# A change to a kernel

A Trainium2 kernel in Tile. Each change is traced through the code before it is run; then its result is given, and at the end why.

## The inputs

From the reference program:

~~~python
D_MODEL = 1024
BATCH = 1
SEQ = 512
DEPTH = 2
DEC_BATCH = 1
DEC_SEQ = 256
PAST_LEN = 128
GRID_W = 64
BLOCK = 128
HEAD_DIM = 64
MIX_WIDTH = D_MODEL
EPS = 1e-6
ROPE_THETA = 10000.0
A_HEADS = 4
A_KV = 2
WINDOW = 128
B_HEADS = 4
B_Q_RANK = 256
B_KV_RANK = 128
B_NOPE = 64
B_ROPE = 32
B_V = 64
C_HEADS = 4
C_KV = 2
D_HEADS = 4
D_QK = 32
D_V = 64
N_ALIBI = A_HEADS + D_HEADS
D_FF = 2816
CONV_W = 3
IN_SIZES = (
    A_HEADS * HEAD_DIM, A_KV * HEAD_DIM, A_KV * HEAD_DIM,
    B_Q_RANK, B_KV_RANK, B_ROPE,
    C_HEADS * HEAD_DIM, C_KV * HEAD_DIM, C_KV * HEAD_DIM,
    D_HEADS * 2 * D_QK, D_HEADS * 2 * D_QK, D_HEADS * D_V,
)
IN_WIDTH = sum(IN_SIZES)
kernel_name = "hybrid_parallel_heads_encoder"
_drawn_inputs = setup_inputs
def setup_inputs(seed: int = 0) -> dict:
    key = jax.random.key(seed)
    ks = jax.random.split(key, 24)
    f32 = jnp.float32
    L = DEPTH
    def nrm(k, shape, scale):
        return jax.random.normal(k, shape, f32) * scale
    def gain(k, shape):
        return 1.0 + 0.05 * jax.random.normal(k, shape, f32)
    return {
        "x_prompt": nrm(ks[0], (BATCH, SEQ, D_MODEL), 1.0),
        "x_sample": nrm(ks[1], (DEC_BATCH, DEC_SEQ, D_MODEL), 1.0),
        "g_attn": gain(ks[2], (L, D_MODEL)),
        "w_in": nrm(ks[3], (L, D_MODEL, IN_WIDTH), D_MODEL ** -0.5),
        "a_sink": nrm(ks[4], (L, A_HEADS), 0.5),
        "b_q_norm": gain(ks[5], (L, B_Q_RANK)),
        "b_w_q_up": nrm(ks[6], (L, B_Q_RANK, B_HEADS * (B_NOPE + B_ROPE)), B_Q_RANK ** -0.5),
        "b_kv_norm": gain(ks[7], (L, B_KV_RANK)),
        "b_w_kv_up": nrm(ks[8], (L, B_KV_RANK, B_HEADS * (B_NOPE + B_V)), B_KV_RANK ** -0.5),
        "c_q_norm": gain(ks[9], (L, HEAD_DIM)),
        "c_k_norm": gain(ks[10], (L, HEAD_DIM)),
        "d_lambda_q1": nrm(ks[11], (L, D_QK), 0.1),
        "d_lambda_k1": nrm(ks[12], (L, D_QK), 0.1),
        "d_lambda_q2": nrm(ks[13], (L, D_QK), 0.1),
        "d_lambda_k2": nrm(ks[14], (L, D_QK), 0.1),
        "d_sub_norm": gain(ks[15], (L, D_V)),
        "w_out": nrm(ks[16], (L, MIX_WIDTH, D_MODEL), MIX_WIDTH ** -0.5),
        "g_ffn": gain(ks[17], (L, D_MODEL)),
        "w_up": nrm(ks[18], (L, D_MODEL, 2 * D_FF), D_MODEL ** -0.5),
        "b_up": nrm(ks[19], (L, 2 * D_FF), 0.02),
        "conv_w": nrm(ks[20], (L, CONV_W, 2 * D_FF), CONV_W ** -0.5),
        "conv_b": nrm(ks[21], (L, 2 * D_FF), 0.02),
        "w_down": nrm(ks[22], (L, D_FF, D_MODEL), D_FF ** -0.5),
        "g_final": gain(ks[23], (D_MODEL,)),
    }
def setup_inputs(seed=0):
    import zlib
    import numpy as np
    out = dict(_drawn_inputs(seed))
    spreads = {}
    factors = {'a_sink': 6.299,
     'b_q_norm': 8.0,
     'b_kv_norm': 7.535,
     'c_q_norm': 8.0,
     'c_k_norm': 8.0,
     'd_lambda_k2': 3.559,
     'b_up': 2.81,
     'conv_b': 2.74}
    for name, (base, spread) in spreads.items():
        noise = np.random.default_rng([zlib.crc32(name.encode()), seed]).standard_normal(out[name].shape)
        drawn = base * np.exp(spread * noise) if base else spread * noise
        out[name] = jnp.asarray(drawn.astype(out[name].dtype))
    for name, factor in factors.items():
        out[name] = (out[name] * factor).astype(out[name].dtype)
    return out
~~~

## The kernel

This version passes the check below. Parts that the changes do not touch are left out, as marked.

~~~python
import math
from contextlib import ExitStack
import numpy as np
import concourse.bass as bass
from concourse import mybir
from concourse._compat import with_exitstack
F32 = mybir.dt.float32
F32R = mybir.dt.float32r
AF = mybir.ActivationFunctionType
ALU = mybir.AluOpType
AX = mybir.AxisListType
PSUM = bass.MemoryType.PSUM
DRAM = bass.MemoryType.DRAM
P = 128
L = 2
KT = 8
TP, TS = 512, 256
T = TP + TS
NT = T // P
SEQ = ((0, TP), (TP, TS))
FT = 22
EPS = 1e-6
NEG = -1.0e30
CHUNKS = ((0, 8), (8, 15), (15, 22))
TILES = {
    "bckv": 768, "bcq0": 512, "bcq1": 640, "ak": 256, "aq0": 0, "aq1": 128,
    "ck": 1184, "cq0": 928, "cq1": 1056, "dk0": 1696, "dq0": 1440, "dk1": 1824, "dq1": 1568,
}
TNAMES = list(TILES)
G_ATTN, G_FFN, BQN, BKVN, CQN, CKN, DSUB, SINK, LAM, BUP, CONVW, CONVB = (
    0, 8, 16, 18, 19, 20, 21, 22, 26, 154, 198, 330)
NPAR = 374
C_ID, C_BLK, C_ONE, C_DQS, C_AT, C_DT, C_KC, C_KS = 0, 128, 130, 131, 133, 517, 1413, 1541
NCON = 1669
WO_PARTS = ((6, 7), (0, 1, 4, 5, 2, 3))
WO_AT = [sum(len(q) for q in WO_PARTS[:i]) for i in range(len(WO_PARTS))]
RING, TMP_BUFS, P_BUFS, PT_BUFS, GH_BUFS = 32, 3, 9, 2, 9
MQ, W_BUFS = 0, 4
LAST_M = 4
WARM = (18, 0)
WSPLIT = 512
HOLD, HOLD_Y = 6, 3
ENG = {"xl": "pdd", "wl": "p", "ul": "ppd", "ssA": "p", "ssB": "ppd", "ssC": "ppd", "ssD": "p", "rot": "p",
       "rot2": "d", "cq": "d", "bl": "dpp", "ql": "p", "olD": "p", "ol": "pdd", "olz": "pd", "acc": "ddp",
       "rbc": "d", "pl": "d", "cmb": "d"}
WHOLD, DHOLD = (1, 3), (6, 7)
PLAN = """
dk0.s dq0.s dk1.s dk0.p dq0.p dq1.p dq1.s vd.0 1D0p vd.s ropec 1D0s 1D1p vd.1 1D1s 2D0p 2D0s
dk1.p 1D2p 2D1p 1D2s vac.s vac.0 ak.s 2D1s 1D3p ak.p aq0.p cv6.s 2D2p 2D2s 1A0p vac.1 aq0.s 1D3s
2D3p 1A0s 1A1p 1A1s aq1.p ck.s aq1.s cq0.s 1A2p 2A0p 1A2s 2A0s cq0.p 2A1p 2D3s 1A3s 1A3p ck.p
2A2p 2A3s cq1.p 1C0p 2A2s latkv.p 2C0p 1C0s cv0.p 2A1s cq1.s 1C1p latkv.s latq.s 2C0s 2A3p
# ... lines 52 to 58 left out
def encoder(ctx: ExitStack, tc, a, y):
# ... lines 60 to 62 left out
    cp = ctx.enter_context(tc.tile_pool(name="cp", bufs=1))
    rp = ctx.enter_context(tc.tile_pool(name="rp", bufs=RING))
    wp = ctx.enter_context(tc.tile_pool(name="wp", bufs=W_BUFS))
    pp = ctx.enter_context(tc.tile_pool(name="pp", bufs=2))
    ps = ctx.enter_context(tc.tile_pool(name="ps", bufs=1, space=PSUM))
    dp = ctx.enter_context(tc.tile_pool(name="dp", bufs=1, space=DRAM))
    con = cp.tile([P, NCON], F32, name="con")
    ident = con[:, C_ID:C_ID + P]
    mhalf = cp.tile([P, 12], F32, name="mhalf")
    pool.memset(mhalf, -0.5)
    def bank(tag, bufs):
        return ps.tile([P, 512], F32, tag=tag, bufs=bufs, name=tag)
    def b_mm():
        return bank("mm", 2)
    def b_sc():
        return bank("sc", 2)
    def b_pt():
        return bank("pt", 2)
    def b_o():
        return bank("o", 1)
    def b_r():
        return bank("r", 1)
    def slot(nm, dtype=F32R):
        return rp.tile([P, T], dtype, tag="t", name=nm)
    def tmp(nm="tmp"):
        return pp.tile([P, T], F32, tag="tmp", bufs=TMP_BUFS, name=nm)
    def behind(later, earlier):
        tc.add_manual_dep(later.ins, earlier.ins.name,
                          mybir.DependencyInfo(mybir.DependencyClass.NoSync, mybir.DependencyReason.DATA),
                          reason="issue order")
    turn = {}
    def eng(nm):
        i = turn[nm] = turn.get(nm, -1) + 1
        return {"d": dve, "p": pool, "a": act}[ENG[nm][i % len(ENG[nm])]]
    def lo(eng, out, src, hi):
        eng.tensor_tensor(out, src, hi.bitcast(F32), op=ALU.subtract)
    def weights(src, n):
        raw = wp.tile([P, 1024], F32, tag="wraw", bufs=2, name="wraw")
        nc.sync.dma_start(out=raw[:, :n], in_=src)
        h = wp.tile([P, 1024], F32R, tag="wh", name="wh")
        l = wp.tile([P, 1024], F32R, tag="wl", name="wl")
        act.activation(h[:, :n], raw[:, :n], AF.Copy)
        for c in range(0, n, WSPLIT):
            sl = slice(c, min(c + WSPLIT, n))
            lo(eng("wl"), l[:, sl], raw[:, sl], h[:, sl])
        return h, l
    def small_weights(src, n):
        raw = wp.tile([P, 1024], F32, tag="wraw", bufs=2, name="uraw")
        nc.sync.dma_start(out=raw[:, :n], in_=src)
        h = wp.tile([P, 256], F32R, tag="uh", bufs=2, name="uh")
        l = wp.tile([P, 256], F32R, tag="ul", bufs=2, name="ul")
        act.activation(h[:, :n], raw[:, :n], AF.Copy)
        lo(eng("ul"), l[:, :n], raw[:, :n], h[:, :n])
        return h, l
    def move(out, in_):
        mq.dma_start(out=out.bitcast(F32), in_=in_.bitcast(F32))
    def acc3(out, terms):
        first = None
        for i, ((ah, al), (bh, bl)) in enumerate(terms):
            m = pe.matmul(out, ah, bh, start=i == 0, stop=False)
            first = first or m
            pe.matmul(out, ah, bl, start=False, stop=False)
            pe.matmul(out, al, bh, start=False, stop=i == len(terms) - 1)
        return first
    def rstd(sqs, n, ncol, dim, banks=None):
        nt = n // P
        b1, b2 = banks or (b_r, b_r)
        s = b1()
        rhs = con[:, C_ONE:C_ONE + 1] if ncol == 1 else con[:, C_BLK:C_BLK + 2]
        for t in range(nt):
            for i, sq in enumerate(sqs):
                m1 = pe.matmul(s[:, t * ncol:(t + 1) * ncol], sq[:, t * P:(t + 1) * P], rhs,
                               start=i == 0, stop=i == len(sqs) - 1)
        r = pp.tile([P, 8], F32, tag="rst", bufs=4, name="rst")
        m = nt * ncol
        m3 = dve.tensor_scalar(r[:, :m], s[:, :m], 1.0 / dim, EPS, op0=ALU.mult, op1=ALU.add)
        pool.tensor_tensor(r[:, :m], r[:, :m], mhalf[:, :m], op=ALU.pow)
        out = b2()
        if ncol > 1:
            w = tmp("rbc")
            wide = w[:, :n].rearrange("p (c d) -> p c d", c=m)
            src = r[:, :m].unsqueeze(2).to_broadcast([P, m, P // ncol])
            e = eng("rbc")
            if e is act:
                act.activation(wide, src, AF.Copy)
            else:
                e.tensor_copy(wide, src)
        for t in range(nt):
            src = w[:, t * P:(t + 1) * P] if ncol > 1 else r[:, t:t + 1].to_broadcast([P, P])
            m2 = pe.transpose(out[:, t * P:(t + 1) * P], src, ident)
        marks[:] = [m1, m2, m3]
        return out
    marks = []
    sums = {}
    normed = []
    def xsquare(x, k, si):
        off, n = SEQ[si]
        sl = slice(off, off + n)
        if "acc" not in sums:
            sums["acc"] = pp.tile([P, T], F32, tag="acc", bufs=1, name="acc")
        acc = sums["acc"]
        if si not in sums:
            sums[si] = [acc[:, sl]]
            act.activation(acc[:, sl], x[k][:, sl], AF.Square)
        else:
            sq = pp.tile([P, TP], F32, tag="ot", bufs=3, name="sq")
            act.activation(sq[:, :n], x[k][:, sl], AF.Square)
            i = eng("acc").tensor_tensor(acc[:, sl], acc[:, sl], sq[:, :n], op=ALU.add)
            if si == 0 and normed and k >= normed[0]:
                behind(i, normed[1])
    def xstat(si):
        r = rstd(sums.pop(si), SEQ[si][1], 1, KT * P, (b_r, b_sc))
        if not (0 in sums or 1 in sums):
            sums.clear()
            normed.clear()
        return r
    def xnorm(x, si, g, xh, xl, r=None, hold=None):
        off, n = SEQ[si]
        sl = slice(off, off + n)
        r = r or xstat(si)
        for k in range(KT):
            t = tmp("xt") if xh else slot("y", F32)
            i = dve.scalar_tensor_tensor(t[:, :n], x[k][:, sl], g[:, k:k + 1], r[:, :n], op0=ALU.mult, op1=ALU.mult)
            if hold and k >= hold[0]:
                behind(i, hold[1])
            if xh is None:
                nc.sync.dma_start(out=y[:, k * T + off:k * T + off + n], in_=t[:, :n])
            else:
                act.activation(xh[k][:, sl], t[:, :n], AF.Copy)
                lo(eng("xl"), xl[k][:, sl], t[:, :n], xh[k][:, sl])
        if si == 1:
            normed[:] = [HOLD, i]
    def pair_tiles(nm):
        h = [slot(f"{nm}h{k}") for k in range(KT)]
        l = [slot(f"{nm}l{k}") for k in range(KT)]
        return h, l
    def attention(l, x, par, sm, xin, loads, ready):
        lam_init = 0.8 - 0.6 * math.exp(-0.3 * l)
        def small(nm, n):
            return pp.tile([P, n], F32, tag=nm, bufs=1, name=nm)
        nsink = small("nsink", 4)
        dve.tensor_scalar(nsink, par[:, SINK:SINK + 4], -1.0, None, op0=ALU.mult)
        lam = small("lam", 2)
        lt = small("lt", 32)
        for i in range(2):
            c = LAM + 64 * i
            dve.tensor_tensor_reduce(lt, par[:, c:c + 32], par[:, c + 32:c + 64], 1.0, 0.0,
                                     ALU.mult, ALU.add, accum_out=lam[:, i:i + 1])
        act.activation(lam, lam, AF.Exp)
        nlam = small("nlam", 1)
        dve.tensor_scalar(nlam, lam[:, 1:2], -lam_init, None, op0=ALU.add)
        dve.tensor_tensor(nlam, nlam, lam[:, 0:1], op=ALU.subtract)
        gsub = small("gsub", 1)
        dve.tensor_scalar(gsub, par[:, DSUB:DSUB + 1], 1.0 - lam_init, None, op0=ALU.mult)
        gcq = small("gcq", 1)
        dve.tensor_scalar(gcq, par[:, CQN:CQN + 1], 0.125, None, op0=ALU.mult)
        xh, xl = xin if xin else pair_tiles("x")
        g = par[:, G_ATTN:G_ATTN + KT]
        wcache = {}
        def wt(nm):
            if nm not in wcache:
                wcache[nm] = weights(a["w_in"][l, TNAMES.index(nm)], 1024)
            return wcache[nm]
        def proj(nm, si):
            h, lw = wt(nm)
            off, n = SEQ[si]
            out = b_mm()
            acc3(out[:, :n], [((h[:, k * P:(k + 1) * P], lw[:, k * P:(k + 1) * P]),
                               (xh[k][:, off:off + n], xl[k][:, off:off + n])) for k in range(KT)])
            return out
        def nat_weights(src, w):
            parts = []
            for k0, k1 in ((0, 3), (3, 6), (6, 8)) if w > 256 else ((0, 4), (4, 8)):
                parts.append((k0, weights(src[:, k0 * w:k1 * w], (k1 - k0) * w)))
            def at(k):
                k0, (h, lw) = [q for q in parts if q[0] <= k][-1]
                c = (k - k0) * w
                return h[:, c:c + w], lw[:, c:c + w]
            return at
        def nat(at, w, t):
            out = b_mm()
            sl = slice(t * P, (t + 1) * P)
            acc3(out[:, :w], [((xh[k][:, sl], xl[k][:, sl]), at(k)) for k in range(KT)])
            return out
        def v_split(vs, t, src):
            for i, v in enumerate(vs):
                s = src[:, 128 * i:128 * i + 128].rearrange("p (h d) -> p h d", h=2)
                act.activation(v[:, t, :, 0:64], s, AF.Copy)
                dve.tensor_tensor(v[:, t, :, 64:128], s, v[:, t, :, 0:64].bitcast(F32), op=ALU.subtract)
        def new_v1(nm):
            return [sm.tile([P, NT, 2, P], F32R, tag="v", bufs=4, name=nm)]
        def new_v(nm):
            return new_v1(nm + "0") + new_v1(nm + "1")
        def p_tile():
            return sm.tile([P, 512], F32, tag="p", bufs=P_BUFS, name="p")
        def stat(nm):
            return pp.tile([P, 4], F32, tag=nm, bufs=6, name=nm)
        def scale_rows(nm, t, r):
            e = eng(nm)
            if e is act:
                act.activation(t, t, AF.Copy, scale=r)
            else:
                e.tensor_scalar(t, t, r, 1.0, op0=ALU.mult, op1=ALU.mult)
        def turned(pt, w):
            ph = sm.tile([P, 512], F32R, tag="ph", bufs=PT_BUFS, name="ph")
            pl = sm.tile([P, 512], F32R, tag="pl", bufs=PT_BUFS, name="pl")
            act.activation(ph[:, :w], pt[:, :w], AF.Copy)
            if eng("pl") is dve:
                lo(dve, pl[:, :w], pt[:, :w], ph[:, :w])
            else:
                act.activation(pl[:, :w].bitcast(F32), pt[:, :w], AF.Copy)
                lo(pool, pl[:, :w], pl[:, :w].bitcast(F32), ph[:, :w])
            return ph, pl
        def pv(vt, hv, j, dst, si, probs):
            off, n = SEQ[si]
            nt = n // P
            o = b_o()
            if si == 0:
                done = 0
                for kt in range(nt):
                    qs = [i for i in range(nt) if probs[i][1] <= kt * P < probs[i][1] + probs[i][2]]
                    c0, w = qs[0] * P, len(qs) * P
                    pt = b_pt()
                    for e, i in enumerate(qs):
                        c = kt * P - probs[i][1]
                        pe.transpose(pt[:, e * P:(e + 1) * P], probs[i][0][:, c:c + P], ident)
                    parts = turned(pt, w)
                    lhs = vt[:, kt, hv, :]
                    c1 = c0 + w
                    for b, e in ((c0, min(done, c1)), (max(c0, done), c1)):
                        if e > b:
                            for q, part in enumerate(parts):
                                pe.matmul(o[:, b:e], lhs, part[:, b - c0:e - c0], start=kt == 0 and q == 0,
                                          stop=kt == nt - 1 and q == 1)
                    done = max(done, c1)
            else:
                pt = b_pt()
                for kt in range(nt):
                    for i in range(nt):
                        c = kt * n + i * P
                        pe.transpose(pt[:, c:c + P], probs[i][0][:, kt * P:(kt + 1) * P], ident)
                parts = turned(pt, 512)
                for kt in range(nt):
                    for q, part in enumerate(parts):
                        pe.matmul(o[:, :n], vt[:, off // P + kt, hv, :], part[:, kt * n:(kt + 1) * n],
                                  start=kt == 0 and q == 0, stop=kt == nt - 1 and q == 1)
            ot = pp.tile([P, TP], F32, tag="ot", bufs=3, name="ot")
            a0, b0 = (0, 64) if j == 0 else (64, 0)
            act.activation(ot[a0:a0 + 64, :n], o[b0:b0 + 64, :n], AF.Copy)
            dve.tensor_tensor(dst[a0:a0 + 64, off:off + n], o[a0:a0 + 64, :n], ot[a0:a0 + 64, :n], op=ALU.add)
        def score(out, mms, q0, k0, n):
            for i, (q, k) in enumerate(mms):
                pe.matmul(out, q[:, q0:q0 + P], k[:, k0:k0 + n], start=i == 0, stop=i == len(mms) - 1)
        def plain(nm, mms, si):
# ... lines 317 to 342 left out
            return probs
        def biased(jobs, escale, sink=None):
            mx, nm, s = stat("mx"), stat("nm"), stat("s")
            m = len(jobs)
# ... lines 347 to 360 left out
        def out_tile(m):
            if m not in o32:
                o32[m] = slot(f"o{m}", F32)
            return o32[m]
        a_q, a_k = {}, {}
        def halves(j):
            return slice(64 * j, 64 * j + 64), slice(64 - 64 * j, 128 - 64 * j)
        def dup_k(dst, j):
            r, q = halves(j)
            for t in dst:
                move(t[q, :], t[r, :])
        def a_proj_q(t, si, src):
            off, n = SEQ[si]
            sl = slice(off, off + n)
            for j in range(2):
                h = 2 * t + j
                if h not in a_q:
                    a_q[h] = slot(f"aq{h}")
                r, q = halves(j)
                scale = 0.125 * 2.0 ** (h + 1)
                act.activation(a_q[h][r, sl], src[r, :n], AF.Copy, scale=scale)
                dve.scalar_tensor_tensor(a_q[h][q, sl], src[r, :n], scale, a_q[h][r, sl].bitcast(F32),
                                         op0=ALU.mult, op1=ALU.subtract)
        def split_k(store, nm, si, src):
            off, n = SEQ[si]
            for j in range(2):
                first = j not in store
                if first:
                    store[j] = (slot(f"{nm}h{j}"), slot(f"{nm}l{j}"))
                r, _ = halves(j)
                kh, kl = store[j]
                act.activation(kh[r, off:off + n], src[r, :n], AF.Copy)
                lo(dve, kl[r, off:off + n], src[r, :n], kh[r, off:off + n])
                if not first:
                    dup_k((kh, kl), j)
        def gqa_mms(q, k):
            return [(q, part) for part in k]
        class AHead:
            def __init__(self, h):
                self.h = h
                self.probs = {}
            def prepare(self):
                pass
            def first(self, si):
                h = self.h
                mms = gqa_mms(a_q[h], a_k[h // 2])
# ... lines 407 to 425 left out
            def second(self, si):
                h = self.h
                pv(v_a[0], h // 2, h % 2, out_tile(h // 2), si, self.probs[si])
        c_q, c_k = {}, {}
        rope = {}
        def load_rope(nm):
            t = sm.tile([P, 2, TP], F32, tag="rope", bufs=1, name="rope" + nm)
            nc.sync.dma_start(out=t, in_=a["rope_" + nm].rearrange("p (c t) -> p c t", c=2))
            rope[nm] = t
        SWAP = [(i + 16) % 32 for i in range(32)]
        def rotate(t, tab, n):
            u = tmp("rot")
            dve.stream_shuffle(u[:, :n], t[:, :n], SWAP)
            eng("rot").tensor_tensor(t[:, :n], t[:, :n], tab[:, 0, :n], op=ALU.mult)
            eng("rot2").tensor_tensor(u[:, :n], u[:, :n], tab[:, 1, :n], op=ALU.mult)
            dve.tensor_tensor(t[:, :n], t[:, :n], u[:, :n], op=ALU.add)
        def c_prep(src, n, gain):
            sq, t = tmp("csq"), tmp("ct")
            act.activation(sq[:, :n], src[:, :n], AF.Square)
            act.activation(t[:, :n], src[:, :n], AF.Copy, scale=gain)
            r = rstd([sq], n, 2, 64)
            rotate(t, rope["c"], n)
            dve.tensor_tensor(t[:, :n], t[:, :n], r[:, :n], op=ALU.mult)
            return t
        def c_proj_q(t, si, src):
            off, n = SEQ[si]
            z = c_prep(src, n, gcq)
            for j in range(2):
                h = 2 * t + j
                if h not in c_q:
                    c_q[h] = slot(f"cq{h}")
                r, q = halves(j)
                act.activation(c_q[h][r, off:off + n], z[r, :n], AF.Copy)
                lo(eng("cq"), c_q[h][q, off:off + n], z[r, :n], c_q[h][r, off:off + n])
        def c_proj_k(si, src):
            split_k(c_k, "ck", si, c_prep(src, SEQ[si][1], par[:, CKN:CKN + 1]))
        class CHead:
            def __init__(self, h):
                self.h = h
                self.probs = {}
            def prepare(self):
                pass
            def first(self, si):
                self.probs[si] = plain("ssC", gqa_mms(c_q[self.h], c_k[self.h // 2]), si)
            def second(self, si):
                h = self.h
                pv(v_c[0], h // 2, h % 2, out_tile(4 + h // 2), si, self.probs[si])
        BSC = 96.0 ** -0.5
# ... lines 474 to 491 left out
        def up(w, names, si):
            off, n = SEQ[si]
            out = b_mm()
            wh, wl = w
            terms = []
            for i, nm in enumerate(names):
                h, lw = b_lat[nm]
                c = slice(i * P, (i + 1) * P)
                terms.append(((wh[:, c], wl[:, c]), (h[:, off:off + n], lw[:, off:off + n])))
            acc3(out[:, :n], terms)
            return out
        def up_q(t):
            return small_weights(a["w_qup"][l, t], 256)
        def b_rope_q(si):
            if "q" not in bst:
                bst["q"] = (slot("qrh"), slot("qrl"))
                bst["qw"] = up_q(2)
            qh, ql = bst["q"]
            off, n = SEQ[si]
            src = up(bst["qw"], ("q0", "q1"), si)
            t = tmp("qr")
            act.activation(t[:, :n], src[:, :n], AF.Copy, scale=BSC)
            rotate(t, rope["b"], n)
            act.activation(qh[:, off:off + n], t[:, :n], AF.Copy)
            lo(eng("ql"), ql[:, off:off + n], t[:, :n], qh[:, off:off + n])
        def b_rope_k(kr):
            u = pp.tile([P, NT, 32], F32, tag="kru", bufs=1, name="kru")
# ... lines 519 to 533 left out
            return out
        def b_pair(what, t, si):
            names, scale = (("kv",), 1.0) if what == "k" else (("q0", "q1"), BSC)
            first = (what, t) not in bst
# ... lines 538 to 562 left out
        def b_values(w, t):
            out = b_mm()
            h, lw = b_lat["kv"]
            sl = slice(t * P, (t + 1) * P)
            acc3(out[:, :256], [((h[:, sl], lw[:, sl]), (w[0][:, :256], w[1][:, :256]))])
            v_split(v_b, t, out)
        class BHead:
            def __init__(self, h):
                self.h = h
                self.probs = {}
            def prepare(self):
                pass
            def first(self, si):
                (qh, ql), (kh, kl) = b_st["q", self.h], b_st["k", self.h]
                self.probs[si] = plain("ssB", [(qh[:96, :], kh[:96, :]), (qh[:96, :], kl[:96, :]), (ql[:96, :], kh[:96, :])],
                                       si)
            def second(self, si):
                h = self.h
                pv(v_b[h // 2], h % 2, h % 2, out_tile(2 + h // 2), si, self.probs[si])
        d_hl, d_st = {}, {}
        def d_proj(what, t, si, src):
            off, n = SEQ[si]
            sl = slice(off, off + n)
            first = (what, t) not in d_hl
            if first:
                d_hl[what, t] = (slot("dh"), slot("dl"))
            h, lw = d_hl[what, t]
            if what == "q":
                sc = con[:, C_DQS + t:C_DQS + t + 1]
                act.activation(h[:, sl], src[:, :n], AF.Copy, scale=sc)
                dve.scalar_tensor_tensor(lw[:, sl], src[:, :n], sc, h[:, sl].bitcast(F32),
                                         op0=ALU.mult, op1=ALU.subtract)
                parts = (h, lw, h)
            else:
                act.activation(h[:, sl], src[:, :n], AF.Copy)
                lo(dve, lw[:, sl], src[:, :n], h[:, sl])
                parts = (h, h, lw)
            if not first:
                for j in range(4):
                    st = d_st[what, 4 * t + j] = slot(f"d{what}{4 * t + j}")
                    for i, part in enumerate(parts):
                        move(st[32 * i:32 * i + 32, :], part[32 * j:32 * j + 32, :])
        class DHead:
            def __init__(self, h):
                self.h = h
                self.probs = {}
            def prepare(self):
                self.st = {(what, m): d_st[what, 2 * self.h + m][:96, :] for m in range(2) for what in "qk"}
            def first(self, si):
                h = self.h
                off, n = SEQ[si]
                nt = n // P
                probs = []
                pq = (p_tile(), p_tile()) if si else None
                for g in range(0, nt, 2):
                    jobs = []
                    for m in range(2):
                        for i in (g, g + 1):
                            u = 384 - i * P
                            p = pq[m][:, i * n:(i + 1) * n] if si else p_tile()
                            jobs.append(([(self.st["q", m], self.st["k", m])], off + i * P, off, n, p,
                                         con[:, C_DT + u:C_DT + u + n]))
                    _, s = biased(jobs, 2.0 ** -(5 + h))
                    dve.reciprocal(s, s)
                    dve.tensor_scalar(s[:, 2:4], s[:, 2:4], nlam, None, op0=ALU.mult)
                    for i in range(2):
                        p, p2 = jobs[i][4], jobs[2 + i][4]
                        scale_rows("ssD", p, s[:, i:i + 1])
                        eng("cmb").scalar_tensor_tensor(p, p2, s[:, 2 + i:3 + i], p, op0=ALU.mult, op1=ALU.add)
                        probs.append((p, 0, n))
                self.probs[si] = probs
            def second(self, si):
                h = self.h
                pv(v_d[h // 2], h % 2, h % 2, out_tile(6 + h // 2), si, self.probs[si])
        first = [t for t in PLAN.split() if t.split(".")[0] in TNAMES]
        if not xin:
            xnorm(x, 1, g, xh, xl)
            warm(WARM[1])
            wt(first[0].split(".")[0])
            loads()
        xnorm(x, 0, g, xh, xl)
        if l:
            xd = dp.tile([P, KT * T], F32, tag="xd", bufs=1, name="xd")
            for k in range(KT):
                nc.sync.dma_start(out=xd[:, k * T:(k + 1) * T], in_=x[k])
        else:
            xd = a["x"]
        kr = pp.tile([P, NT, 32], F32, tag="kr", bufs=1, name="kr")
        v_a, v_b, v_c, v_d = [], [], [], []
        nat_w, bst, xn, oh, ol = {}, {}, [], {}, {}
        def values_ac(ts):
            if "ac" not in nat_w:
                nat_w["ac"] = nat_weights(a["w_n1"][l], 288)
                v_a.extend(new_v1("va"))
                v_c.extend(new_v1("vc"))
            for t in ts:
                src = nat(nat_w["ac"], 288, t)
                v_split((v_a[0], v_c[0]), t, src)
                act.activation(kr[:, t, :], src[:, 256:288], AF.Copy)
        def values_d(ts):
            if "d" not in nat_w:
                nat_w["d"] = nat_weights(a["w_n2"][l], 256)
                v_d.extend(new_v("vd"))
            for t in ts:
                v_split(v_d, t, nat(nat_w["d"], 256, t))
        def latent_kv(si):
            b_norm(("kv",), [proj("bckv", si)], par[:, BKVN:BKVN + 1], si)
        def latent_q(si):
            b_norm(("q0", "q1"), [proj("bcq0", si), proj("bcq1", si)], par[:, BQN:BQN + 2], si)
# ... lines 672 to 685 left out
        def values_b(ts):
            if not v_b:
                v_b.extend(new_v("vb"))
                bst["vw"] = small_weights(a["w_kvup"][l][:, 256:512], 256)
            for t in ts:
                b_values(bst["vw"], t)
        def rope_k():
            bst["k"] = b_rope_k(kr)
        def reload():
            for k in range(KT):
                t = slot(f"x{k}", F32)
                nc.sync.dma_start(out=t, in_=xd[:, k * T:(k + 1) * T])
                xn.append(t)
        def wout(part, m, si):
            ks = WO_PARTS[part]
            nk = len(ks)
# ... lines 702 to 720 left out
        def run(nm, fn, *args):
            return lambda si: fn(*args, si, proj(nm, si))
        steps = {
            "ak": run("ak", split_k, a_k, "ak"), "aq0": run("aq0", a_proj_q, 0), "aq1": run("aq1", a_proj_q, 1),
            "ck": run("ck", c_proj_k), "cq0": run("cq0", c_proj_q, 0), "cq1": run("cq1", c_proj_q, 1),
            "dk0": run("dk0", d_proj, "k", 0), "dk1": run("dk1", d_proj, "k", 1),
            "dq0": run("dq0", d_proj, "q", 0), "dq1": run("dq1", d_proj, "q", 1),
            "latkv": latent_kv, "latq": latent_q, "ropeq": b_rope_q,
            "pk0": lambda si: b_pair("k", 0, si), "pk1": lambda si: b_pair("k", 1, si),
            "pq0": lambda si: b_pair("q", 0, si), "pq1": lambda si: b_pair("q", 1, si),
        }
        for m in range(KT):
            steps[f"cv{m}"] = lambda si, m=m: convert(m, si)
            for part in range(len(WO_PARTS) - 1):
                steps[f"w{part}{m}"] = lambda si, part=part, m=m: wout(part, m, si)
        tiles = {"0": (0, 1), "1": (2, 3), "s": (4, 5)}
        values = {"vac": values_ac, "vd": values_d, "vb": values_b}
        whole = {"ropec": lambda: load_rope("c"), "ropeb": lambda: load_rope("b"), "ropek": rope_k, "reload": reload}
        for tok in PLAN.split():
            if tok[0] in "12":
                hd = heads[tok[1:3]]
                si = "ps".index(tok[3])
                if tok[0] == "1":
                    if not hd.probs:
                        hd.prepare()
                    hd.first(si)
                else:
                    hd.second(si)
                continue
            nm, _, si = tok.partition(".")
            if nm in whole:
                whole[nm]()
# ... lines 753 to 759 left out
        for m, si in [(m, si) for m in range(e) for si in (1, 0)] + [(m, si) for si in (1, 0) for m in range(e, KT)]:
# ... lines 761 to 765 left out
    def mlp(l, x, par, mp, u, ready):
        xh, xl = u
        g = par[:, G_FFN:G_FFN + KT]
        xnorm(x, 0, g, xh, xl)
        def upw(col):
            return weights(a["w_up"][l, col], 1024)
        tiles, bufs = {}, {}
        def up(col, si):
            if col not in tiles:
                tiles[col] = upw(col)
                hb = mp.tile([P, T + 3], F32, tag="hb", bufs=3, name="hb")
# ... lines 777 to 786 left out
        def conv(col):
            hb = bufs[col]
            t = mp.tile([P, T + 1], F32, tag="cv", bufs=4, name="cv")
            w = CONVW + 3 * col
            act.activation(t, hb[:, 1:T + 2], AF.Identity, bias=par[:, CONVB + col:CONVB + col + 1],
                           scale=par[:, w + 1:w + 2])
            dve.scalar_tensor_tensor(t, hb[:, 0:T + 1], par[:, w:w + 1], t, op0=ALU.mult, op1=ALU.add)
            dve.scalar_tensor_tensor(t, hb[:, 2:T + 3], par[:, w + 2:w + 3], t, op0=ALU.mult, op1=ALU.add)
            return t
        seq = [(c, 1) for c in (0, FT, 1)] + [(c, 0) for c in (0, FT, 1)] + [(FT + 1, 0), (FT + 1, 1)]
        seq += [(c, si) for i in range(2, FT) for c in (i, FT + i) for si in (0, 1)]
        def ff(i):
# ... lines 799 to 805 left out
            gh = mp.tile([P, T], F32R, tag="gh", bufs=GH_BUFS, name="gh")
# ... lines 807 to 852 left out
    def norm_sample(nm, l, col):
        def go(x):
            h, lw = pair_tiles(nm)
            xnorm(x, 1, par[l][:, col:col + KT], h, lw)
            return h, lw
        return go
    x = [slot(f"x{k}", F32) for k in range(KT)]
    par = {}
    def warm(n):
        if n:
            w = b_mm()
            for _ in range(n):
                pe.matmul(w, zero[:, :P], zero[:, :512], start=True, stop=True)
    def load_par(l):
        par[l] = cp.tile([P, NPAR], F32, tag="par", bufs=1, name="par")
        nc.sync.dma_start(out=par[l], in_=a["par"][l])
    def load_x(si):
        off, n = SEQ[si]
        for k in range(KT):
            nc.sync.dma_start(out=x[k][:, off:off + n], in_=a["x"][:, k * T + off:k * T + off + n])
            xsquare(x, k, si)
    def more_loads():
        load_x(0)
        nc.sync.dma_start(out=con[:, C_AT:], in_=a["con"][:, C_AT:])
    zero = rp.tile([P, 2 * T], mybir.dt.bfloat16, tag="t", name="zero")
    dve.memset(zero, 0.0)
    warm(WARM[0])
    load_x(1)
    nc.sync.dma_start(out=con[:, :C_AT], in_=a["con"][:, :C_AT])
    load_par(0)
    xin = None
    gf = cp.tile([P, KT], F32, name="gf")
    nc.sync.dma_start(out=gf, in_=a["gfin"])
    def next_norm(l):
        def go(x):
            if l == L:
                return [xstat(0)]
            load_par(l)
            return norm_sample("x", l, G_ATTN)(x)
        return go
    for l in range(L):
        with tc.tile_pool(name="at", bufs=1, reuse_waits="tile") as sm:
            x, u = attention(l, x, par[l], sm, xin, more_loads, norm_sample("u", l, G_FFN))
        with tc.tile_pool(name="ml", bufs=1, reuse_waits="tile") as mp:
            xin = mlp(l, x, par[l], mp, u, next_norm(l + 1))
    rs = xstat(1)
    xnorm(x, 0, gf, None, None, xin[0], (HOLD_Y, marks[2]))
    xnorm(x, 1, gf, None, None, rs)
def _constants():
    f = np.float32
    con = np.zeros((P, NCON), f)
# ... lines 904 to 915 left out
    pos = np.arange(TP, dtype=f)
    def cs(ps):
        ang = (ps[:, None] * inv[None, :]).astype(f)
        return np.cos(ang).astype(f), np.sin(ang).astype(f)
# ... lines 920 to 922 left out
    b = np.stack([np.tile(np.concatenate([c, c], 1).T, (4, 1)), np.tile(np.concatenate([-s, s], 1).T, (4, 1))], 1)
    parts = [cs(np.floor(pos / f(64))), cs(pos % f(64))] * 2
# ... lines 925 to 928 left out
def _tiles(w, cols):
    k = w.shape[0] // P
    return np.stack([w[:, c:c + P].reshape(k, P, P).transpose(1, 0, 2).reshape(P, k * P) for c in cols])
def _rows(w):
    k = w.shape[0] // P
    return w.reshape(k, P, -1).transpose(1, 0, 2).reshape(P, -1)
def _pack(i):
# ... lines 936 to 940 left out
    out["w_in"] = np.stack([_tiles(win[l], TILES.values()) for l in range(L)])
# ... lines 942 to 954 left out
    def col(v):
        return v.reshape(-1, P).T
    def rep(v):
        return np.broadcast_to(v.reshape(1, -1), (P, v.size))
    par = []
    for l in range(L):
        cw = i["conv_w"][l].reshape(3, 44, P).transpose(2, 1, 0).reshape(P, 132)
        lam = np.concatenate([i["d_lambda_q1"][l], i["d_lambda_k1"][l], i["d_lambda_q2"][l], i["d_lambda_k2"][l]])
        par.append(np.concatenate([
            col(i["g_attn"][l]), col(i["g_ffn"][l]), col(i["b_q_norm"][l]), col(i["b_kv_norm"][l]),
            col(np.tile(i["c_q_norm"][l], 2)), col(np.tile(i["c_k_norm"][l], 2)), col(np.tile(i["d_sub_norm"][l], 2)),
# ... lines 966 to 970 left out
def kernel(**inputs):
# ... lines 972 to 976 left out
    aps = {n: nc.dram_tensor(n, v.shape, mybir.dt.from_np(v.dtype), kind="ExternalInput").ap()
           for n, v in arrays.items()}
    y = nc.dram_tensor("y", (P, KT * T), F32, kind="ExternalOutput").ap()
# ... lines 980 to 985 left out
~~~

## The check

Each version is built for the chip and then run in the instruction-level simulator with its race detector on. The run must end, and the outputs must be finite and agree with the reference within bounds. A version can fail by a data race, a semaphore race, a deadlock, NaN or inf, wrong values, a read of memory that it has not written, or a refusal by the build. The simulator fills memory that was never written with NaN and refuses most reads of bytes that still belong to an earlier tile. Tile gives a tile its slot at its first write; tiles of one tag take their slots in the order in which the code first writes them, while other ready work may be reordered; a deadlock over slots is found when the kernel is built.

## Change 1, to the kernel above

~~~diff
--- before.py
+++ after.py
@@ -37,7 +37,7 @@
 RING, TMP_BUFS, P_BUFS, PT_BUFS, GH_BUFS = 32, 3, 9, 2, 9
 MQ, W_BUFS = 0, 4
 LAST_M = 4
-WARM = (18, 0)
+WARM = 18
 WSPLIT = 512
 HOLD, HOLD_Y = 6, 3
 ENG = {"xl": "pdd", "wl": "p", "ul": "ppd", "ssA": "p", "ssB": "ppd", "ssC": "ppd", "ssD": "p", "rot": "p",
@@ -90,15 +90,25 @@
         tc.add_manual_dep(later.ins, earlier.ins.name,
                           mybir.DependencyInfo(mybir.DependencyClass.NoSync, mybir.DependencyReason.DATA),
                           reason="issue order")
+    lane = {}
+    def queue(*ins):
+        for i in ins:
+            e = i.ins.engine
+            if e in lane:
+                behind(i, lane[e])
+            lane[e] = i
     turn = {}
     def eng(nm):
         i = turn[nm] = turn.get(nm, -1) + 1
         return {"d": dve, "p": pool, "a": act}[ENG[nm][i % len(ENG[nm])]]
     def lo(eng, out, src, hi):
-        eng.tensor_tensor(out, src, hi.bitcast(F32), op=ALU.subtract)
-    def weights(src, n):
+        return eng.tensor_tensor(out, src, hi.bitcast(F32), op=ALU.subtract)
+    def load_weights(src, n):
         raw = wp.tile([P, 1024], F32, tag="wraw", bufs=2, name="wraw")
         nc.sync.dma_start(out=raw[:, :n], in_=src)
+        return raw
+    def weights(src, n):
+        raw = load_weights(src, n)
         h = wp.tile([P, 1024], F32R, tag="wh", name="wh")
         l = wp.tile([P, 1024], F32R, tag="wl", name="wl")
         act.activation(h[:, :n], raw[:, :n], AF.Copy)
@@ -133,6 +143,11 @@
             for i, sq in enumerate(sqs):
                 m1 = pe.matmul(s[:, t * ncol:(t + 1) * ncol], sq[:, t * P:(t + 1) * P], rhs,
                                start=i == 0, stop=i == len(sqs) - 1)
+        out = spread(s, n, ncol, dim, b2)
+        marks.insert(0, m1)
+        return out
+    def spread(s, n, ncol, dim, b2):
+        nt = n // P
         r = pp.tile([P, 8], F32, tag="rst", bufs=4, name="rst")
         m = nt * ncol
         m3 = dve.tensor_scalar(r[:, :m], s[:, :m], 1.0 / dim, EPS, op0=ALU.mult, op1=ALU.add)
@@ -150,7 +165,7 @@
         for t in range(nt):
             src = w[:, t * P:(t + 1) * P] if ncol > 1 else r[:, t:t + 1].to_broadcast([P, P])
             m2 = pe.transpose(out[:, t * P:(t + 1) * P], src, ident)
-        marks[:] = [m1, m2, m3]
+        marks[:] = [m2, m3]
         return out
     marks = []
     sums = {}
@@ -200,22 +215,6 @@
         lam_init = 0.8 - 0.6 * math.exp(-0.3 * l)
         def small(nm, n):
             return pp.tile([P, n], F32, tag=nm, bufs=1, name=nm)
-        nsink = small("nsink", 4)
-        dve.tensor_scalar(nsink, par[:, SINK:SINK + 4], -1.0, None, op0=ALU.mult)
-        lam = small("lam", 2)
-        lt = small("lt", 32)
-        for i in range(2):
-            c = LAM + 64 * i
-            dve.tensor_tensor_reduce(lt, par[:, c:c + 32], par[:, c + 32:c + 64], 1.0, 0.0,
-                                     ALU.mult, ALU.add, accum_out=lam[:, i:i + 1])
-        act.activation(lam, lam, AF.Exp)
-        nlam = small("nlam", 1)
-        dve.tensor_scalar(nlam, lam[:, 1:2], -lam_init, None, op0=ALU.add)
-        dve.tensor_tensor(nlam, nlam, lam[:, 0:1], op=ALU.subtract)
-        gsub = small("gsub", 1)
-        dve.tensor_scalar(gsub, par[:, DSUB:DSUB + 1], 1.0 - lam_init, None, op0=ALU.mult)
-        gcq = small("gcq", 1)
-        dve.tensor_scalar(gcq, par[:, CQN:CQN + 1], 0.125, None, op0=ALU.mult)
         xh, xl = xin if xin else pair_tiles("x")
         g = par[:, G_ATTN:G_ATTN + KT]
         wcache = {}
@@ -580,28 +579,31 @@
                 h = self.h
                 pv(v_b[h // 2], h % 2, h % 2, out_tile(2 + h // 2), si, self.probs[si])
         d_hl, d_st = {}, {}
+        def d_parts(what, t):
+            if (what, t) not in d_hl:
+                d_hl[what, t] = (slot("dh"), slot("dl"))
+            return d_hl[what, t]
+        def d_stack(what, t):
+            h, lw = d_hl[what, t]
+            for j in range(4):
+                st = d_st[what, 4 * t + j] = slot(f"d{what}{4 * t + j}")
+                for i, part in enumerate((h, lw, h) if what == "q" else (h, h, lw)):
+                    move(st[32 * i:32 * i + 32, :], part[32 * j:32 * j + 32, :])
         def d_proj(what, t, si, src):
             off, n = SEQ[si]
             sl = slice(off, off + n)
             first = (what, t) not in d_hl
-            if first:
-                d_hl[what, t] = (slot("dh"), slot("dl"))
-            h, lw = d_hl[what, t]
+            h, lw = d_parts(what, t)
             if what == "q":
                 sc = con[:, C_DQS + t:C_DQS + t + 1]
                 act.activation(h[:, sl], src[:, :n], AF.Copy, scale=sc)
                 dve.scalar_tensor_tensor(lw[:, sl], src[:, :n], sc, h[:, sl].bitcast(F32),
                                          op0=ALU.mult, op1=ALU.subtract)
-                parts = (h, lw, h)
             else:
                 act.activation(h[:, sl], src[:, :n], AF.Copy)
                 lo(dve, lw[:, sl], src[:, :n], h[:, sl])
-                parts = (h, h, lw)
             if not first:
-                for j in range(4):
-                    st = d_st[what, 4 * t + j] = slot(f"d{what}{4 * t + j}")
-                    for i, part in enumerate(parts):
-                        move(st[32 * i:32 * i + 32, :], part[32 * j:32 * j + 32, :])
+                d_stack(what, t)
         class DHead:
             def __init__(self, h):
                 self.h = h
@@ -634,13 +636,165 @@
             def second(self, si):
                 h = self.h
                 pv(v_d[h // 2], h % 2, h % 2, out_tile(6 + h // 2), si, self.probs[si])
-        first = [t for t in PLAN.split() if t.split(".")[0] in TNAMES]
+        def start():
+            rx = pp.tile([P, T], F32, tag="acc", bufs=1, name="rx")
+            span = [slice(o, o + n) for o, n in SEQ]
+            sums, rs = {}, {}
+            def hi(si, k):
+                queue(act.activation(xh[k][:, span[si]], x[k][:, span[si]], AF.Copy, scale=g[:, k:k + 1]))
+            def low(si, k):
+                queue(dve.scalar_tensor_tensor(xl[k][:, span[si]], x[k][:, span[si]], g[:, k:k + 1],
+                                               xh[k][:, span[si]].bitcast(F32), op0=ALU.mult, op1=ALU.subtract))
+            def square(si, k, e):
+                n = SEQ[si][1]
+                sq = pp.tile([P, TP], F32, tag="ot", bufs=3, name="sq")
+                src = x[k][:, span[si]]
+                queue(act.activation(sq[:, :n], src, AF.Square) if e is act else
+                      dve.tensor_tensor(sq[:, :n], src, src, op=ALU.mult))
+                return sq
+            def add(si, sq):
+                s, i = sums.setdefault(si, (b_r(), []))
+                i.append(sq)
+                nt = SEQ[si][1] // P
+                for t in range(nt):
+                    queue(pe.matmul(s[:, t:t + 1], sq[:, t * P:(t + 1) * P], con[:, C_ONE:C_ONE + 1],
+                                    start=len(i) == 1 and t == 0, stop=len(i) == KT and t == nt - 1))
+            def scale(si):
+                r = rs[si] = spread(sums[si][0], SEQ[si][1], 1, KT * P, b_sc)
+                queue(*marks)
+                return r
+            def keep(si):
+                queue(act.activation(rx[:, span[si]], rs[si][:, :SEQ[si][1]], AF.Copy))
+            raw = {}
+            def load(nm):
+                raw[nm] = load_weights(a["w_in"][l, TNAMES.index(nm)], 1024)
+            def whi(nm):
+                wcache[nm] = (wp.tile([P, 1024], F32R, tag="wh", name="wh"), wp.tile([P, 1024], F32R, tag="wl", name="wl"))
+                queue(act.activation(wcache[nm][0], raw[nm], AF.Copy))
+            def wlo(nm, *engines):
+                h, lw = wcache[nm]
+                for i, e in enumerate(engines):
+                    c = slice(512 * i, 512 * i + 512)
+                    queue(lo(e, lw[:, c], raw[nm][:, c], h[:, c]))
+            def project(nm, si, each=lambda k: None):
+                h, lw = wcache[nm]
+                out = b_mm()[:, :SEQ[si][1]]
+                for k in range(KT):
+                    c = slice(k * P, (k + 1) * P)
+                    queue(pe.matmul(out, h[:, c], xh[k][:, span[si]], start=k == 0, stop=False),
+                          pe.matmul(out, h[:, c], xl[k][:, span[si]], start=False, stop=False),
+                          pe.matmul(out, lw[:, c], xh[k][:, span[si]], start=False, stop=k == KT - 1))
+                    each(k)
+                return out
+            def evict(nm, si, src):
+                what, t = nm[1], int(nm[2])
+                h, lw = d_parts(what, t)
+                n = SEQ[si][1]
+                z = tmp("dx")
+                if what == "q":
+                    i = dve.scalar_tensor_tensor(z[:, :n], src, con[:, C_DQS + t:C_DQS + t + 1], rx[:, span[si]],
+                                                 op0=ALU.mult, op1=ALU.mult)
+                else:
+                    i = dve.tensor_tensor(z[:, :n], src, rx[:, span[si]], op=ALU.mult)
+                queue(i)
+                yield
+                queue(act.activation(h[:, span[si]], z[:, :n], AF.Copy))
+                yield
+                queue(lo(dve, lw[:, span[si]], z[:, :n], h[:, span[si]]))
+                if (nm, 1 - si) in gone:
+                    d_stack(what, t)
+                gone.append((nm, si))
+                yield
+            gone = []
+            load("dk0")
+            load("dq0")
+            loads()
+            load("dk1")
+            load("dq1")
+            for k in range(KT):
+                hi(1, k)
+                low(1, k)
+            sq = [square(1, k, e) for k, e in ((0, act), (1, dve), (2, act))]
+            whi("dk0")
+            for k, e in ((3, dve), (4, act), (5, dve), (6, act), (7, dve)):
+                add(1, sq.pop(0))
+                sq.append(square(1, k, e))
+            for q in sq:
+                add(1, q)
+            wlo("dk0", pool, dve)
+            whi("dq0")
+            scale(1)
+            hi(0, 0)
+            sq = [square(0, 0, act)]
+            wlo("dq0", dve, dve)
+            keep(1)
+            low(0, 0)
+            e0 = evict("dk0", 1, project("dk0", 1))
+            hi(0, 1)
+            sq.append(square(0, 1, act))
+            next(e0)
+            low(0, 1)
+            next(e0)
+            e1 = evict("dq0", 1, project("dq0", 1))
+            hi(0, 2)
+            next(e0)
+            low(0, 2)
+            next(e1)
+            hi(0, 3)
+            next(e1)
+            low(0, 3)
+            next(e1)
+            for k in range(4, KT):
+                hi(0, k)
+                low(0, k)
+            whi("dk1")
+            wlo("dk1", dve, dve)
+            def each(k):
+                if k < KT - 2:
+                    sq.append(square(0, k + 2, act))
+                add(0, sq[k])
+            e0 = evict("dk0", 0, project("dk0", 0, each))
+            whi("dq1")
+            wlo("dq1", dve, dve)
+            scale(0)
+            keep(0)
+            e1 = evict("dk1", 1, project("dk1", 1))
+            for e in (e0, e1, e0, e1, e0, e1):
+                next(e)
+            e0 = evict("dq1", 1, project("dq1", 1))
+            for e in (e0, e0, e0):
+                next(e)
+            lane.clear()
+            xnorm(x, 1, g, xh, xl, rs[1])
+            for nm in ("dq0", "dq1"):
+                for _ in evict(nm, 0, project(nm, 0)):
+                    pass
+            lane.clear()
+            xnorm(x, 0, g, xh, xl, rs[0])
+            return [f"{nm}.{'ps'[si]}" for nm, si in gone]
+        done = []
         if not xin:
-            xnorm(x, 1, g, xh, xl)
-            warm(WARM[1])
-            wt(first[0].split(".")[0])
-            loads()
-        xnorm(x, 0, g, xh, xl)
+            done = start()
+        else:
+            xnorm(x, 0, g, xh, xl)
+        nsink = small("nsink", 4)
+        dve.tensor_scalar(nsink, par[:, SINK:SINK + 4], -1.0, None, op0=ALU.mult)
+        lam = small("lam", 2)
+        lt = small("lt", 32)
+        for i in range(2):
+            c = LAM + 64 * i
+            dve.tensor_tensor_reduce(lt, par[:, c:c + 32], par[:, c + 32:c + 64], 1.0, 0.0,
+                                     ALU.mult, ALU.add, accum_out=lam[:, i:i + 1])
+        act.activation(lam, lam, AF.Exp)
+        nlam = small("nlam", 1)
+        dve.tensor_scalar(nlam, lam[:, 1:2], -lam_init, None, op0=ALU.add)
+        dve.tensor_tensor(nlam, nlam, lam[:, 0:1], op=ALU.subtract)
+        gsub = small("gsub", 1)
+        dve.tensor_scalar(gsub, par[:, DSUB:DSUB + 1], 1.0 - lam_init, None, op0=ALU.mult)
+        gcq = small("gcq", 1)
+        dve.tensor_scalar(gcq, par[:, CQN:CQN + 1], 0.125, None, op0=ALU.mult)
+        if not xin:
+            nc.sync.dma_start(out=con[:, C_AT:], in_=a["con"][:, C_AT:])
         if l:
             xd = dp.tile([P, KT * T], F32, tag="xd", bufs=1, name="xd")
             for k in range(KT):
@@ -737,6 +891,8 @@
         values = {"vac": values_ac, "vd": values_d, "vb": values_b}
         whole = {"ropec": lambda: load_rope("c"), "ropeb": lambda: load_rope("b"), "ropek": rope_k, "reload": reload}
         for tok in PLAN.split():
+            if tok in done:
+                continue
             if tok[0] in "12":
                 hd = heads[tok[1:3]]
                 si = "ps".index(tok[3])
@@ -863,23 +1019,21 @@
             w = b_mm()
             for _ in range(n):
                 pe.matmul(w, zero[:, :P], zero[:, :512], start=True, stop=True)
-    def load_par(l):
+    def load_par(l, q=nc.sync):
         par[l] = cp.tile([P, NPAR], F32, tag="par", bufs=1, name="par")
-        nc.sync.dma_start(out=par[l], in_=a["par"][l])
+        q.dma_start(out=par[l], in_=a["par"][l])
     def load_x(si):
         off, n = SEQ[si]
         for k in range(KT):
             nc.sync.dma_start(out=x[k][:, off:off + n], in_=a["x"][:, k * T + off:k * T + off + n])
-            xsquare(x, k, si)
     def more_loads():
         load_x(0)
-        nc.sync.dma_start(out=con[:, C_AT:], in_=a["con"][:, C_AT:])
     zero = rp.tile([P, 2 * T], mybir.dt.bfloat16, tag="t", name="zero")
     dve.memset(zero, 0.0)
-    warm(WARM[0])
+    warm(WARM)
+    load_par(0, nc.scalar)
     load_x(1)
-    nc.sync.dma_start(out=con[:, :C_AT], in_=a["con"][:, :C_AT])
-    load_par(0)
+    nc.scalar.dma_start(out=con[:, :C_AT], in_=a["con"][:, :C_AT])
     xin = None
     gf = cp.tile([P, KT], F32, name="gf")
     nc.sync.dma_start(out=gf, in_=a["gfin"])
~~~

### Trace

1. The hunks, in order.
- `WARM` becomes a scalar.
- New `queue`/`lane`: NoSync edges that fix the issue order per engine. `lo` returns its instruction. `load_weights` is split out (tag `wraw`, 2 slots).
- `rstd` is split into `rstd` and `spread`; `marks` is rebuilt.
- The small parameters (`nsink`, `lam`, `nlam`, `gsub`, `gcq`) move behind the start.
- `d_parts` and `d_stack` are split out of `d_proj`.
- New `start()` for layer 0: tags `acc`, `ot` (3), `rst` (4), `wraw` (2), `wh`/`wl` (4), `tmp` (3), `t` (32), PSUM `r` (1), `sc` (2), `mm` (2).
- The `con[:, C_AT:]` load moves into `attention`.
- PLAN tokens in `done` are skipped.
- `load_x` loses `xsquare`; layer 0's `par` and `con[:, :C_AT]` load from the scalar queue.

2. `marks` ends as `[m1, m2, m3]` after the insert, so `marks[2]` is still `m3`. `d_stack` moves the same parts in the same order. The moved parameters are written before the PLAN loop, whose closures read them. The `con[:, C_AT:]` load also precedes that loop, and `start()` reads only columns 130 to 132 and `ident`, all below `C_AT` = 133.

3. Sync queue: x(1) ×8, `gf`, dk0, dq0, x(0) ×8, dk1, dq1. Does `wraw` block? dk1 needs dk0's slot, freed by `whi("dk0")` and `wlo("dk0")`; dq1 needs dq0's, freed by `whi`/`wlo("dq0")`. These depend only on earlier loads. The x(0) loads stand ahead of dk1, so `hi(0, k)` is not held behind it.

4. `ot` with 3 slots, sample. Squares 0, 1, 2 take the slots. Each trip is `add(1, sq.pop(0))` followed by a new square, so square 3 waits for add 0, and square 7 for add 4. The adds need only their squares and `con`. `square(0, 0)` needs the slot of sample square 5, freed by `for q in sq: add(1, q)`.

5. `ot`, prompt. Squares 0 and 1 are held until `each`. At k=0 square 2 takes the third slot. At k=1 square 3 waits for `add(0, sq[0])`, which PE runs after the k=0 projection matmuls; those need `xh[0]`, `xl[0]` and dk0 weights, all earlier in the lanes. At k=5 square 7 waits for add 4; k=6, 7 only add. All `hi(0, k)` precede these squares on ACT, so PE never waits on an ACT instruction that stands behind a blocked square.

6. Accumulation in `add`. `start=len(i) == 1 and t == 0` is set once per bank. The Trainium skill, "PSUM — Partial Sum Buffer", states that the first flag clears the written-bits of the whole bank on the quadrants written, and that later groups in disjoint columns then overwrite. Output covers 128 partitions; column 0 starts, columns 1 to 3 overwrite on the first square and add on the next seven. Its warning concerns a second first flag in that bank: the interleaved `start=k == 0` matmuls go to an `mm` bank. The `r` bank for the prompt waits on `m3` of `scale(1)`, which is earlier on DVE. `setdefault(si, (b_r(), []))` creates seven unused tiles per sequence; a slot is given at first write, so they take none. How the builder treats never-written tiles and `stop` on only the last column, the Trainium skill does not say.

7. `mm` banks with 2 slots, in order: warm, dk0.s, dq0.s, dk0.p, dk1.s, dq1.s, dq0.p, dq1.p. Each after warm is released by the `z` instruction of `evict`. No cycle forms. `z` has one PSUM tensor input and `rx` from SBUF, legal on DVE.

8. `tmp` with 3 slots: z tiles are written in pairs at most and each generator gets three `next` calls (e0: 3, e1: 3, then 3+3, then 3), so every `lo` that frees a z is emitted. The `xt` tiles of `xnorm` follow.

9. `sc` with 2 slots: `rs[1]` and `rs[0]` are both live until the two `xnorm` calls; no other `b_sc` call lies in `start()`. ACT (`keep`) and DVE (`xnorm`) read one bank; Tile serialises same-bank pairs of two engines within a tile.

10. Values. `xh + xl = x·g` without the norm; the projection is multiplied by `rx`, whose column is the token's rstd on every partition (transpose of a broadcast column). This is the same product as before. Does `xnorm(x, 1, ...)` overwrite the sample columns too early? The sample projections dk0, dq0, dk1, dq1 are all traced before it, so the write-after-read edge holds. dq0.p and dq1.p come after it but read columns 0:512, still unnormalised, and `xnorm(x, 0, ...)` follows them. `rx[:, 0:512]` is written by `keep(0)` before z(dk0.p), `rx[:, 512:768]` by `keep(1)` before z(dk0.s).

11. `gone`: dk0.s, dq0.s, dk0.p (stack k0), dk1.s, dq1.s, dq0.p (stack q0), dq1.p (stack q1). These match the PLAN tokens. `dk1.p` is not done: it runs `proj` with the cached weights on normalised x, finds `first` false and stacks. Four `wh`/`wl` tiles fill `W_BUFS` = 4; dk1 stays live until `dk1.p`, as in the PLAN before, while dk0, dq0, dq1 are freed for `vd.0`'s two parts.

12. Ring `t`, 32 slots. x 8, xh 8, xl 8 = 24; `zero` is freed after the warm-up. dk0 pair 26, dq0 pair 28, stack k0 takes four: 32. The dk1 pair then needs dk0's pair freed, which happens when the 12 moves end; they need only `lo` of e0, which stands ahead of e1's `lo` on DVE, and e0's `h`, ahead of e1's `h` on ACT. The dq1 pair comes next: live are 24 + dq0 2 + stack 4 + dk1 2 = 32. A free slot must come from x, xh, xl, dq0, dk1 or the stack.

13. Who can free one? x[k] is last read by `xnorm(x, 0, ...)` in layer 0. In the passing code both norms precede the PLAN, so the eight x slots were free; now x stays live. `xnorm(x, 0)` writes `xh[k][:, 0:512]` after `project("dq1", 0)` has read it. That projection needs an `mm` bank: dq1.s is freed by its z, which does run. Its `xt` tiles need `tmp`: z(dq1.s) holds one slot while its `h` write waits. `xnorm(x, 1)` is unlaned and can cycle through the other two. z(dq0.p) frees after `h`/`lo` into the existing dq0 pair; `lane.clear()` removed the edge behind the blocked `h`. The q0 stack wants four more slots but is only moves. z(dq1.p) holds a second `tmp` slot, blocked on the dq1 pair. One slot remains: `xnorm(x, 0)` runs k=0 through it, and x[0] is released, then x[1] and so on. The first `xt` write follows z(dq1.p) in tag order, which is satisfiable.

14. So a way out exists through one `tmp` slot, if the scheduler runs later ready work ahead of the blocked ring writes, which Tile does for ready work. Ring order is then dq1 pair, q0 stack (4), q1 stack (4): ten slots against x's 8, dq0's 2, dq1's 2. `slot("y")` is not involved. The `mq` definition is left out.

15. Weighing. No race, unwritten read or wrong value was found. The riskiest access is the first write of the dq1 pair into a full ring; it is closed by `lane.clear()` and `xnorm(x, 0, g, xh, xl, rs[0])` freeing x. A slot deadlock at build remains the leading risk, a refusal over the `add` flags or unused tiles the second. A pass is forecast.

Verdict before the run: it passes the check (chance of passing: 62 in 100).

### Result

The version deadlocked.

~~~text
DeadlockException: Deadlock detected!
Tile ropeb_3200 (needed by I-3201, InstDMACopy from kernel.py::432) is waiting for a slot of tag 'rope' of pool 'at' (bufs=1); all of that tag's slots are held by ropec_848.
Tile par_9382 (needed by I-9383, InstDMACopy from kernel.py::1024) is waiting for a slot of tag 'par' (without tag= or offset=, a tile's tag is its name) of pool 'cp' (bufs=1); all of that tag's slots are held by par_104.
Tile dk3_450 (needed by I-451, InstDMACopy from kernel.py::128) is waiting for a slot of tag 't' of pool 'rp' (bufs=32); all of that tag's slots are held by dh_258, dh_292, dh_431, dk0_438, dk1_442, dk2_446, dl_259, dl_293, x0_75, x1_76, x2_77, x3_78, x4_79, x5_80, x6_81, x7_82, xh0_120, xh1_121, xh2_122, xh3_123, xh4_124, xh5_125, xh6_126, xh7_127, xl0_128, xl1_129, xl2_130, xl3_131, xl4_132, xl5_133, xl6_134, xl7_135.
Tile mm_563 (needed by I-564, InstMatmult from kernel.py::684) is waiting for a slot of tag 'mm' (without tag= or offset=, a tile's tag is its name) of pool 'ps' (bufs=2); all of that tag's slots are held by mm_455, mm_518.
Tile wh_1271 (needed by I-1273, InstActivation from kernel.py::114) is waiting for a slot of tag 'wh' (without tag= or offset=, a tile's tag is its name) of pool 'wp' (bufs=4); all of that tag's slots are held by wh_308, wh_390, wh_658, wh_665.
Tile wraw_1283 (needed by I-1284, InstDMACopy from kernel.py::108) is waiting for a slot of tag 'wraw' (without tag= or offset=, a tile's tag is its name) of pool 'wp' (bufs=2); all of that tag's slots are held by wraw_1269, wraw_1276.
If the tiles on a line above must be live at the same time, raise bufs= for their tag or give some of them another tag.
  line 1134, in kernel: with _tile.TileContext(nc, schedule_with_timeline_sim=True) as tc:
~~~

## Trying a fix

The line for dk3_450 lists 32 't' holders: 24 x, xh and xl tiles, the dk0 and dq0 pairs, dh_431 and three stack tiles. In `for e in (e0, e1, e0, e1, e0, e1)` the dk1 `h` write comes before e0's third step, whose `d_stack` needs four slots when three are left. The dk0 pair stays held for dk3's moves. The dk1 `lo`, next in tag order, blocks the DVE lane and z(dq1.s), so the later `xt` tiles of tag `tmp` wait and `xnorm(x, 0, ...)` cannot free x. Thus mm_563 waits too. The change's `d_stack` call inside `evict` set this off. Stacking can wait until x can be freed: 24 plus four pairs is exactly 32. Only reordering dk1 would leave the dq1 pair short of a slot.

~~~diff
--- before.py
+++ after.py
@@ -702,6 +702,4 @@
                 yield
                 queue(lo(dve, lw[:, span[si]], z[:, :n], h[:, span[si]]))
-                if (nm, 1 - si) in gone:
-                    d_stack(what, t)
                 gone.append((nm, si))
                 yield
@@ -772,4 +770,6 @@
             lane.clear()
             xnorm(x, 0, g, xh, xl, rs[0])
+            for nm in ("dk0", "dq0", "dq1"):
+                d_stack(nm[1], int(nm[2]))
             return [f"{nm}.{'ps'[si]}" for nm, si in gone]
         done = []
~~~

All four pairs now fit beside x, xh and xl, so both lanes finish without a stack slot. The last norm frees eight x slots for the k0 and q0 stacks; their moves free the dk0 and dq0 pairs for q1's four tiles. By `dk1.p`, heads D0 and D1 have been used, which makes room for its stack. No space is added. Remaining risks are the PSUM sum groups, values never yet compared, and a slot wait further on. Chance of passing: 77 in 100.

The patched version passed the check.

The pass confirms that deferring the three stacks ends the slot cycle; the patched version was not run on a chip. It cures the fault. In exchange, the k0 stack moves can no longer start before the last norm begins to free x slots. Finishing e0 before e1's `h` is another place. The try's "short of a slot" does not show that this order would deadlock, since `xnorm(x, 0, ...)` could still free x; that order was not run.

## Why change 1 failed

The check states the deciding rule: a tile gets its slot at its first write, and tiles of one tag are first written in code order, so one tile that waits holds back every later tile of its tag. Before the change both layer-0 norms preceded every stack, and the eight x slots were free by then.

On a chip. The build stops while the instructions are being ordered, so no program exists and nothing reaches a chip.

The trace in hindsight. Step 12 found the ring full but ordered the writes wrongly: "stack k0 takes four: 32. The dk1 pair then needs dk0's pair freed". It assumed that the stack came first. Stepping through the yields gives z, z, h, h, then `lo` and stack.

Step 13 is false at "dq1.s is freed by its z, which does run": that `z` is queued behind dk1's blocked `lo`, before `lane.clear()`. As it has not been written, it holds no `tmp` slot, and the `xt` tiles come after it in tag order, so the claim that `xnorm(x, 1)` can cycle through the other two slots is false as well. This also undoes step 7's "No cycle forms", step 14's "a way out exists" and step 15's statement that the full ring "is closed by" `lane.clear()` and the last `xnorm`. The first blocked write is dk3, before the dq1 pair.

The `add` flags and the unused tiles, named as a second risk, stand unchanged in the patched version, and the check accepts both.

To carry over. When a change reorders the first writes of one Tile tag, for example by interleaving generators, list those writes in the order in which the code emits them and count live slots at each. At a full ring, check that the instruction freeing a slot is not behind the blocked write by tag order or a manual issue edge.
